# A change to a kernel

A Trainium2 kernel in Tile. Each change is traced through the code before it is run; then its result is given, and at the end why.

## The reference

~~~python
import jax, jax.numpy as jnp
from jax import lax
import numpy as np
D_MODEL = 1024
BATCH = 1
SEQ = 2048
DEPTH = 1
CHUNK = 64
D_POOL = D_MODEL // 2
POOL_WINDOWS = (2, 4, 8, 16)
N_POOL_GROUPS = len(POOL_WINDOWS)
POOL_GROUP_DIM = D_POOL // N_POOL_GROUPS
D_ATTN = D_MODEL - D_POOL
N_HEADS = 8
HEAD_DIM = D_ATTN // N_HEADS
LEFT_CHUNKS = 8
BAND = LEFT_CHUNKS + 1
REL_MAX = 128
REL_MIN = CHUNK - 1
N_REL = REL_MIN + REL_MAX + 1
D_FF = 4 * D_MODEL
D_IN = D_POOL + 3 * D_ATTN
N_MOD = 6
ALPHA = (2.0 * DEPTH) ** 0.25
BETA = (8.0 * DEPTH) ** -0.25
LN_EPS = 1e-5
MASK_VALUE = -1e30
kernel_name = "hybrid_pool_chunkattn_deepnorm_adaln"
def layer_norm(x, g, b):
    x32 = x.astype(jnp.float32)
    mu = jnp.mean(x32, axis=-1, keepdims=True)
    var = jnp.mean(jnp.square(x32 - mu), axis=-1, keepdims=True)
    y = (x32 - mu) * lax.rsqrt(var + LN_EPS)
    return (y * g.astype(jnp.float32) + b.astype(jnp.float32)).astype(x.dtype)
def pool_mixer(u, w_pool, pool_scale):
    S = u.shape[1]
    u32 = u.astype(jnp.float32)
    cs = jnp.pad(jnp.cumsum(u32, axis=1), ((0, 0), (1, 0), (0, 0)))
    t = jnp.arange(S)
    outs = []
    for g, w in enumerate(POOL_WINDOWS):
        lo, hi = g * POOL_GROUP_DIM, (g + 1) * POOL_GROUP_DIM
        start = jnp.maximum(t + 1 - w, 0)
        count = (t + 1 - start).astype(jnp.float32)
        window_sum = cs[:, 1:, lo:hi] - cs[:, start, lo:hi]
        pooled = window_sum / count[None, :, None] - u32[..., lo:hi]
        outs.append(jnp.einsum('bsc,cd->bsd', pooled.astype(u.dtype), w_pool[g]))
    return jnp.concatenate(outs, axis=-1) * pool_scale
def chunked_attention(q, k, v, rel_bias):
    B, S, H, Dh = q.shape
    NC = S // CHUNK
    qc = q.reshape(B, NC, CHUNK, H, Dh)
    pad = ((0, 0), (LEFT_CHUNKS, 0), (0, 0), (0, 0), (0, 0))
    kc = jnp.pad(k.reshape(B, NC, CHUNK, H, Dh), pad)
    vc = jnp.pad(v.reshape(B, NC, CHUNK, H, Dh), pad)
    band_idx = jnp.arange(NC)[:, None] + jnp.arange(BAND)[None, :]
    kb = kc[:, band_idx].reshape(B, NC, BAND * CHUNK, H, Dh)
    vb = vc[:, band_idx].reshape(B, NC, BAND * CHUNK, H, Dh)
    scores = jnp.einsum('bnqhd,bnkhd->bnhqk', qc, kb).astype(jnp.float32) * (Dh ** -0.5)
    q_pos = jnp.arange(CHUNK) + LEFT_CHUNKS * CHUNK
    k_pos = jnp.arange(BAND * CHUNK)
    rel = jnp.clip(q_pos[:, None] - k_pos[None, :], -REL_MIN, REL_MAX) + REL_MIN
    bias = rel_bias.astype(jnp.float32)[:, rel]
    valid = jnp.repeat(band_idx >= LEFT_CHUNKS, CHUNK, axis=1)
    scores = jnp.where(valid[None, :, None, None, :], scores + bias[None, None], MASK_VALUE)
    probs = jax.nn.softmax(scores, axis=-1).astype(v.dtype)
    out = jnp.einsum('bnhqk,bnkhd->bnqhd', probs, vb)
    return out.reshape(B, S, H * Dh)
def setup_inputs(seed: int = 0) -> dict:
    key = jax.random.key(seed)
    ks = jax.random.split(key, 16)
    f32 = jnp.float32
    nrm = lambda k, shape, s: jax.random.normal(k, shape, f32) * s
    return {
        "x": nrm(ks[0], (BATCH, SEQ, D_MODEL), 1.0),
        "c": nrm(ks[1], (BATCH, D_MODEL), 1.0),
        "w_ada": nrm(ks[2], (DEPTH, D_MODEL, N_MOD * D_MODEL), 0.1 * D_MODEL ** -0.5),
        "b_ada": nrm(ks[3], (DEPTH, N_MOD * D_MODEL), 0.02),
        "w_in": nrm(ks[4], (DEPTH, D_MODEL, D_IN), D_MODEL ** -0.5),
        "w_pool": nrm(ks[5], (DEPTH, N_POOL_GROUPS, POOL_GROUP_DIM, POOL_GROUP_DIM), POOL_GROUP_DIM ** -0.5),
        "pool_scale": 1.0 + nrm(ks[6], (DEPTH, D_POOL), 0.1),
        "rel_bias": nrm(ks[7], (DEPTH, N_HEADS, N_REL), 0.1),
        "w_out": nrm(ks[8], (DEPTH, D_MODEL, D_MODEL), BETA * D_MODEL ** -0.5),
        "ln1_g": 1.0 + nrm(ks[9], (DEPTH, D_MODEL), 0.02),
        "ln1_b": nrm(ks[10], (DEPTH, D_MODEL), 0.02),
        "w_ff1": nrm(ks[11], (DEPTH, D_MODEL, D_FF), D_MODEL ** -0.5),
        "w_ff2": nrm(ks[12], (DEPTH, D_FF, D_MODEL), BETA * D_FF ** -0.5),
        "ln2_g": 1.0 + nrm(ks[13], (DEPTH, D_MODEL), 0.02),
        "ln2_b": nrm(ks[14], (DEPTH, D_MODEL), 0.02),
    }
def reference(x, c, w_ada, b_ada, w_in, w_pool, pool_scale, rel_bias, w_out,
              ln1_g, ln1_b, w_ff1, w_ff2, ln2_g, ln2_b):
    B, S, _ = x.shape
    c_act = jax.nn.silu(c)
    for l in range(DEPTH):
        mod = jnp.einsum('bd,de->be', c_act, w_ada[l]) + b_ada[l]
        sh1, sc1, g1, sh2, sc2, g2 = [m[:, None, :] for m in jnp.split(mod, N_MOD, axis=-1)]
        h = x * (1.0 + sc1) + sh1
        proj = jnp.einsum('bsd,de->bse', h, w_in[l])
        u = proj[..., :D_POOL]
        q, k, v = jnp.split(proj[..., D_POOL:], 3, axis=-1)
        q = q.reshape(B, S, N_HEADS, HEAD_DIM)
        k = k.reshape(B, S, N_HEADS, HEAD_DIM)
        v = v.reshape(B, S, N_HEADS, HEAD_DIM)
        y_pool = pool_mixer(u, w_pool[l], pool_scale[l])
        y_attn = chunked_attention(q, k, v, rel_bias[l])
        y = jnp.einsum('bse,ed->bsd', jnp.concatenate([y_pool, y_attn], axis=-1), w_out[l])
        x = layer_norm(ALPHA * x + (1.0 + g1) * y, ln1_g[l], ln1_b[l])
        h = x * (1.0 + sc2) + sh2
        f = jnp.square(jax.nn.relu(jnp.einsum('bsd,df->bsf', h, w_ff1[l])))
        f = jnp.einsum('bsf,fd->bsd', f, w_ff2[l])
        x = layer_norm(ALPHA * x + (1.0 + g2) * f, ln2_g[l], ln2_b[l])
    return x
_drawn_inputs = setup_inputs
def setup_inputs(seed=0):
    import zlib
    import numpy as np
    out = dict(_drawn_inputs(seed))
    spreads = {}
    factors = {'rel_bias': 8.0, 'ln1_g': 2.735, 'ln1_b': 2.763, 'ln2_g': 2.75, 'ln2_b': 2.873}
    for name, (base, spread) in spreads.items():
        noise = np.random.default_rng([zlib.crc32(name.encode()), seed]).standard_normal(out[name].shape)
        drawn = base * np.exp(spread * noise) if base else spread * noise
        out[name] = __import__('jax').numpy.asarray(drawn.astype(out[name].dtype))
    for name, factor in factors.items():
        out[name] = (out[name] * factor).astype(out[name].dtype)
    return out
~~~

## The kernel

This version passes the check below. Parts that the changes do not touch are left out, as marked.

~~~python
from contextlib import ExitStack
import concourse.bass as bass
import concourse.tile as tile
from concourse import mybir
from concourse._compat import with_exitstack
from concourse.masks import make_identity
F32 = mybir.dt.float32
F32R = mybir.dt.float32r
AF = mybir.ActivationFunctionType
ALU = mybir.AluOpType
T, D, H, DH, NF = 2048, 1024, 8, 64, 4096
ALPHA = 2.0 ** 0.25
EPS = 1e-5
WINDOWS = (2, 4, 8, 16)
BIG = 1e30
V_C, V_SH1, V_SC1, V_SH2, V_SC2, V_G, V_B, V_PS, V_CNT = 0, 8, 16, 24, 32, 40, 48, 56, 60
NV = 60 + 64
@with_exitstack
def trunk_layer(ctx: ExitStack, tc: tile.TileContext, xT, x, wada1, wada2, vecs, rows, win, wpT, wout,
                bias, w1, w2, out):
    nc = tc.nc
    PS, DR = bass.MemoryType.PSUM, bass.MemoryType.DRAM
    ctx.enter_context(tc.manual_schedule())
    const = ctx.enter_context(tc.tile_pool(name="const", bufs=1))
    stream = ctx.enter_context(tc.tile_pool(name="stream", bufs=1))
    dram = ctx.enter_context(tc.tile_pool(name="scratch", bufs=1, space=DR))
    yS = [dram.tile([8, 128, 8, 128], F32, name=f"yS{i}") for i in range(2)]
    kS = [dram.tile([64, 2, 512], F32R, name=f"kS{i}") for i in range(8)]
    vS = [dram.tile([128, 4, 2, 128], F32R, name=f"vS{i}") for i in range(4)]
    woS = dram.tile([4, 128, 1024], F32, name="woS")
    gS = [dram.tile([1, 1024], F32, name=f"gS{i}") for i in range(2)]
    hS = dram.tile([128, 8, 1024], F32, name="hS")
    xS = [dram.tile([1024, 1024], F32, name=f"xS{i}") for i in range(2)]
    ident = const.tile([128, 128], F32, name="ident")
    make_identity(nc, ident)
    ones = const.tile([128, 1], F32, name="ones")
    nc.vector.memset(ones, 1.0)
    mhalf = const.tile([128, 1], F32, name="mhalf")
    nc.gpsimd.memset(mhalf, -0.5)
    vec = const.tile([128, NV], F32, name="vec")
    nc.sync.dma_start(vec, vecs)
    mod1 = const.tile([128, 8, 2], F32, name="mod1")
    mods = const.tile([128, 2, 8], F32, name="mods")
    small = ctx.enter_context(tc.tile_pool(name="small", bufs=2))
    def split(hl_h, hl_l, src, low):
        nc.scalar.copy(hl_h, src)
        low.tensor_sub(hl_l, src, hl_h.bitcast(F32))
    class Stream:
        def __init__(self):
            self.items, self.raw, self.hl = [], {}, {}
            self.n_dma = self.n_split = 0
        def add(self, src, low, mul=None, dst=None):
            self.items.append((src, low, mul, dst))
            return len(self.items) - 1
        def dma_to(self, i):
            while self.n_dma <= min(i, len(self.items) - 1):
                r = stream.tile([128, 1024], F32, name="raw", tag="raw", bufs=2)
                nc.sync.dma_start(r, self.items[self.n_dma][0])
                self.raw[self.n_dma] = r
                self.n_dma += 1
        def split_to(self, i):
            for _ in self.split_some(i):
                pass
        def split_some(self, i):
            while self.n_split <= min(i, len(self.items) - 1):
                j = self.n_split
                self.n_split += 1
                self.dma_to(j)
                r = self.raw.pop(j)
                _, low, mul, dst = self.items[j]
                if mul is not None:
                    mul(r)
                hl = dst() if dst else stream.tile([128, 2, 1024], F32R, name="hl", tag="hl", bufs=3)
# ... lines 74 to 78 left out
        def get(self, i, ahead=2):
            if ahead is not None:
                self.split_to(i + ahead)
            return self.hl.pop(i)
    st = Stream()
    FIRST = ("A0", "V0", "U0")
    ORDER = [["A1", "U1", "A2", "V1", "A3", "U2", "A4", "V2", "A5", "U3", "A6", "V3", "A7"],
             ["A0", "V0", "A1", "U2", "A2", "V1", "A3", "U3", "A4", "V2", "A5", "A6", "V3", "A7", "U0", "U1"]]
    PAIRS = ((0, "V3", "A7"), (1, "A0", "V0"), (1, "U0", "U1"))
# ... lines 88 to 92 left out
    late = {}
# ... lines 94 to 101 left out
                def mul(r, n=n):
                    r3 = r.rearrange("p (k c) -> p k c", k=2)
                    nc.vector.tensor_mul(r3, r3, late["g2"][:, None, n * 512:n * 512 + 512].to_broadcast([128, 2, 512]))
# ... lines 105 to 107 left out
    bigp = tc.tile_pool(name="big", bufs=1, side="right")
    big = bigp.__enter__()
    hT = big.tile([128, 2, 8, 1024], F32R, name="hT", tag="big")
    e = small.tile([128, 8], F32, name="e")
    cs = const.tile([128, 8], F32, name="cs")
# ... lines 113 to 118 left out
    psL = tc.tile_pool(name="psL", bufs=1, space=PS)
    psR = tc.tile_pool(name="psR", bufs=1, space=PS, side="right")
    pp, pr = psL.__enter__(), psR.__enter__()
    def dbank():
        return pp.tile([128, 512], F32, name="d", tag="d", bufs=3)
    def wide(tag):
        return (pr if tag == "S" else pp).tile([128, 1024], F32, name=tag, tag=tag, bufs=1)
    def narrow(w=512):
        return pr.tile([128, w], F32, name="pv", tag="pv", bufs=1)
    adap = tc.tile_pool(name="ada", bufs=1)
    ada = adap.__enter__()
    NF0 = len(FIRST)
    wf = ada.tile([128, 2, 8, NF0, 128], F32R, name="wf")
# ... lines 132 to 135 left out
    def load0(k):
        wr = ada.tile([128, NF0, 128], F32, name="wr", bufs=3)
        for j, name in enumerate(FIRST):
            nc.sync.dma_start(wr[:, j, :], win[where[name[0]] + int(name[1]), :, k * 128:k * 128 + 128])
        sc = ada.tile([128, 8, 128], F32, name="sc", bufs=3)
        nc.sync.dma_start(sc, wada1[8 + k])
        sh = ada.tile([128, 8, 128], F32, name="sh", bufs=3)
        nc.sync.dma_start(sh, wada1[k])
        xk = ada.tile([128, 1024], F32, name="xk", bufs=3)
        nc.sync.dma_start(xk, xT[k, :, 0:1024])
        ld[k] = (wr, sh, sc, xk)
    def low0(k):
        nc.vector.tensor_sub(hT[:, 1, k, :], ld[k][3], hT[:, 0, k, :].bitcast(F32))
    def dense0(k):
        for c in range(NF0):
            for tb in range(2):
                for i, (a, b) in enumerate(((0, 0), (1, 0), (0, 1))):
                    nc.tensor.matmul(first[c, tb], wf[:, a, k, c, :], hT[:, b, k, tb * 512:tb * 512 + 512],
                                     start=(k == 0 and i == 0), stop=(k == 7 and i == 2))
    def early0(k):
        wr, sh, sc, xk = ld[k]
        nc.gpsimd.tensor_mul(sc, sc, cs[:, :, None].to_broadcast([128, 8, 128]))
        split(wf[:, 0, k], wf[:, 1, k], wr, nc.gpsimd)
    load0(0)
    load0(1)
    early0(0)
    for k in range(8):
# ... lines 163 to 165 left out
        ac = ada.tile([128, 3, 128], F32, name="ac", bufs=2)
        for j in range(2):
            nc.vector.tensor_scalar(ac[:, j, :], sh[:, j, :], cs[:, j:j + 1], None, op0=ALU.mult)
        for j in range(2, 8):
            nc.vector.scalar_tensor_tensor(ac[:, j % 2, :], sh[:, j, :], cs[:, j:j + 1], ac[:, j % 2, :],
                                           op0=ALU.mult, op1=ALU.add)
        nc.vector.reduce_sum(ac[:, 2, :], sc.rearrange("p k c -> p c k"), axis=mybir.AxisListType.X)
        pm = wide("T")
        nc.tensor.matmul(pm[:, 0:1], ac[:, 0, :], ones, start=True, stop=False)
        nc.tensor.matmul(pm[:, 0:1], ac[:, 1, :], ones, start=False, stop=True)
        nc.tensor.matmul(pm[:, 1:2], ac[:, 2, :], ones, start=True, stop=True)
        if k:
            low0(k - 1)
# ... lines 179 to 182 left out
        nc.scalar.activation(xk, xk, AF.Identity, bias=mod1[:, k, 0:1], scale=mod1[:, k, 1:2])
        nc.scalar.copy(hT[:, 0, k, :], xk)
    low0(7)
    st.split_to(1)
    dense0(7)
    adap.__exit__(None, None, None)
    attnp = tc.tile_pool(name="attn", bufs=1)
    ap = attnp.__enter__()
    uh = ap.tile([128, 4, 16], F32, name="uh")
    nc.gpsimd.memset(uh, 0.0)
    later, clock = [], [0]
    def after(n, f):
        later.append((clock[0] + n, f))
    def tick(n=1):
        clock[0] += n
        while later and later[0][0] <= clock[0]:
            later.pop(0)[1]()
    def flush():
        while later:
            later.pop(0)[1]()
    def xr_tile():
        return ap.tile([128, 512], F32, name="xr", tag="xr", bufs=4)
    def h_pieces(tb):
        c0, cols = 1024 + tb * 512, slice(tb * 512, tb * 512 + 512)
        rs = {}
        def load(k):
            rs[k] = xr_tile()
            nc.sync.dma_start(rs[k], xT[k, :, c0:c0 + 512])
        for k in range(4):
            load(k)
        yield
        for k in range(10):
            if k < 8:
                r = rs[k]
                nc.gpsimd.tensor_scalar(r, r, mod1[:, k, 1:2], mod1[:, k, 0:1], op0=ALU.mult, op1=ALU.add)
            if 1 <= k < 9:
                nc.scalar.copy(hT[:, 0, k - 1, cols], rs[k - 1])
            if k >= 2:
                nc.vector.tensor_sub(hT[:, 1, k - 2, cols], rs.pop(k - 2), hT[:, 0, k - 2, cols].bitcast(F32))
                if k + 2 < 8:
                    load(k + 2)
            if k < 7 or k == 9:
                yield
    Qt, Kt, Vt = {}, {}, {}
    def alloc(hf, kind, idx):
        if kind == "A":
            Qt[hf, idx] = ap.tile([128, 1024], F32R, name="q", bufs=2)
            Kt[hf, idx] = kk = ap.tile([128, 2, 1536], F32R, name="k", bufs=2)
            if hf:
                for s in range(2):
                    nc.sync.dma_start(kk[64 * s:64 * s + 64, :, 0:512].bitcast(F32), kS[idx].bitcast(F32))
        elif kind == "V":
            Vt[hf, idx] = vv = ap.tile([128, 12, 2, 128], F32R, name="v", bufs=2)
            if hf:
                nc.sync.dma_start(vv[:, 0:4].bitcast(F32), vS[idx].bitcast(F32))
    def evac(hf, kind, idx, tb, ps, bank):
        cols = slice(tb * 512, tb * 512 + 512)
        if kind == "A":
# ... lines 241 to 248 left out
            nc.vector.tensor_sub(kk[64:128, 1, kc], ps[64:128], kk[64:128, 0, kc].bitcast(F32))
            def copy():
                nc.sync.dma_start(kk[0:64, :, kc].bitcast(F32), kk[64:128, :, kc].bitcast(F32))
                if hf == 0 and tb == 1:
                    nc.sync.dma_start(kS[idx].bitcast(F32), kk[64:128, :, kc].bitcast(F32))
            after(12, copy)
        elif kind == "V":
            vv = Vt[hf, idx]
            vt = ap.tile([128, 512], F32, name="vt", bufs=1)
# ... lines 258 to 269 left out
        else:
            wd = WINDOWS[idx]
            flush()
            u = ap.tile([128, 528], F32, name="u", bufs=1)
# ... lines 274 to 276 left out
            ws = [ap.tile([128, 528], F32, name=f"ws{i}", bufs=1) for i in range(2)]
            cur, lo, sh, i = u, 0, 1, 0
            while sh < wd:
# ... lines 280 to 282 left out
                for _ in range(3):
                    yield
            pl = ws[i][:, 16:528]
            for _ in range(20 - 3 * (idx + 1)):
                yield
            if hf == 0 and tb == 0:
                nc.vector.tensor_mul(cur[:, 16:32], cur[:, 16:32], vec[:, V_CNT + 16 * idx:V_CNT + 16 * idx + 16])
            nc.vector.scalar_tensor_tensor(pl, cur[:, 16:528], 1.0 / wd, u[:, 16:528], op0=ALU.mult,
                                           op1=ALU.subtract)
            after(12, lambda: nc.sync.dma_start(
                yS[hf][tb * 4:tb * 4 + 4, :, idx, :].rearrange("t p c -> p t c"),
                pl.rearrange("p (t c) -> p t c", t=4)))
    def run(g):
        for _ in g:
            pass
    done, pend = set(), []
    def both(c, name):
        for tb in range(2):
            yield from evac(0, name[0], int(name[1]), tb, first[c, tb], dbank)
    for c, name in enumerate(FIRST):
        alloc(0, name[0], int(name[1]))
        g = both(c, name)
        pend.append((g, (0, name), name[0]))
    scored, valued = [0], [0]
    def finish_evacs(n=1):
        kinds = set()
        for p in list(pend):
            if p[2] in kinds:
                continue
            kinds.add(p[2])
            if next(p[0], "end") == "end":
                pend.remove(p)
                if p[1]:
                    done.add(p[1])
    def wout_half(t, n, k, yc, ps):
        cols = slice(n * 512, n * 512 + 512)
        for i, (a, b) in enumerate(((0, 0), (0, 1), (1, 0))):
            nc.tensor.matmul(ps, yc[:, a, k, :], hT[:, b, k, cols], start=(k == 0 and i == 0), stop=(k == 7 and i == 2))
    def blocks():
        for hf in range(2):
            names = list(ORDER[hf])
            while names:
                group = [names.pop(0)]
                if names and (hf, group[0], names[0]) in PAIRS:
                    group.append(names.pop(0))
                for tb in range(2):
                    for name in group:
                        yield hf, name, tb
    def dense():
        w, open_, side = {}, [], iter(())
        for hf, name, tb in blocks():
            kind, idx = name[0], int(name[1])
            while tb == 0 and ((kind == "A" and scored[0] < 8 * (hf * 8 + idx - 1)) or (
                    kind == "V" and valued[0] < 16 * (hf * 4 + idx - 1))):
                yield "blocked"
            item = a_items[hf, name]
            if tb == 0:
                st.split_to(item)
                w[name] = st.get(item, None).rearrange("p a (k c) -> p a k c", k=8)
                alloc(hf, kind, idx)
                open_.append(item)
            prep = st.split_some(open_[0] + 2)
            if (hf, name, tb) in ((0, "V3", 1), (1, "A0", 0), (1, "A0", 1), (1, "U0", 1)):
                run(side)
                side = iter(()) if (hf, name, tb) == (1, "A0", 1) else wo_pieces(0) if name == "U0" else h_pieces(hf)
                next(side, None)
            ps = dbank()
            n = 0
            for k in range(8):
                for a, b in ((0, 0), (0, 1), (1, 0)):
                    nc.tensor.matmul(ps, w[name][:, a, k, :], hT[:, b, k, tb * 512:tb * 512 + 512],
                                     start=(n == 0), stop=(n == 23))
                    n += 1
                    yield
                if k in (2, 4, 6):
                    next(prep, None)
                if k % 2:
                    next(side, None)
            if tb:
                open_.remove(item)
            run(prep)
            pend.append((evac(hf, kind, idx, tb, ps, dbank), (hf, name) if tb else None, kind))
        run(side)
        side = wo_pieces(1)
        next(side)
        for t in range(3):
            st.split_to(yi[2])
            y3.append(st.get(yi[t], None).rearrange("p a (k c) -> p a k c", k=8))
            p3.append(dbank())
            for k in range(8):
                wout_half(t, 0, k, y3[t], p3[t])
                yield
                next(side, None)
        run(side)
    y3, p3 = [], []
    rest = [31 * 48 - 24]
    dn = dense()
    def step(n, evacs=True):
        for i in range(n):
            tick()
            if evacs:
                finish_evacs()
                if i % 2:
                    finish_evacs()
            got = next(dn, "end")
            rest[0] -= got is None
            if got == "end":
                for _ in range(n - i):
                    if evacs:
                        finish_evacs()
                    tick()
                return 0
            if got == "blocked":
                return n - i
        return 0
    def ensure(hf, name):
        while (hf, name) not in done:
            step(1)
    def extras(part, xr_tile, xa_tile):
        jobs = []
        def ada_job(v, what, k, n, box):
            def load():
                box[k, n] = xr_tile()
                c = v * 1024 + n * 512
                nc.sync.dma_start(box[k, n], wada2[k, :, c:c + 512])
            def work():
                if (k, n) == (0, 0):
                    box["xa"] = xa_tile()
                xa, r = box["xa"][:, n * 512:n * 512 + 512], box.pop((k, n))
                if k == 0:
                    nc.vector.tensor_scalar(xa, r, cs[:, 0:1], None, op0=ALU.mult)
                else:
                    nc.vector.scalar_tensor_tensor(xa, r, cs[:, k:k + 1], xa, op0=ALU.mult, op1=ALU.add)
            return load, work
        def row_job(gi, n, box):
            def load():
                box["b", n] = xr_tile()
                nc.sync.dma_start(box["b", n][0:1, :], rows[gi:gi + 1, n * 512:n * 512 + 512])
            def work():
                ps, xa = dbank(), box["xa"][:, n * 512:n * 512 + 512]
                nc.tensor.matmul(ps[0:1, :], ones, xa, start=True, stop=True)
                nc.vector.scalar_tensor_tensor(xa[0:1], ps[0:1, :], 1.0, box.pop(("b", n))[0:1, :], op0=ALU.add,
                                               op1=ALU.add)
                after(8, lambda: nc.sync.dma_start(gS[gi][:, n * 512:n * 512 + 512], xa[0:1]))
            return load, work
        def col_job(m, vb, box):
            def work():
                ps, xa = dbank(), box["xa"]
                for j in range(8):
                    nc.tensor.matmul(ps[:, j:j + 1], xa[:, j * 128:j * 128 + 128], ones, start=True, stop=True)
                nc.vector.scalar_tensor_tensor(mods[:, m, :], ps[:, 0:8], float(m), vec[:, vb:vb + 8],
                                               op0=ALU.add, op1=ALU.add)
            return (lambda: None), work
        def pool_job(g, n, box):
            def load():
                box[g, n] = xr_tile()
                nc.sync.dma_start(box[g, n], wout[g, :, n * 512:n * 512 + 512])
                if n == 0:
                    box["wp", g] = ap.tile([128, 128], F32, name="wp", bufs=2)
                    nc.sync.dma_start(box["wp", g], wpT[g])
            def scale():
                r = box[g, n]
                nc.gpsimd.tensor_scalar(r, r, vec[:, V_PS + g:V_PS + g + 1], 1.0, op0=ALU.mult, op1=ALU.mult)
            def work():
                if n == 0:
                    box["o"] = xa_tile()
                ps, o = dbank(), box["o"][:, n * 512:n * 512 + 512]
                nc.tensor.matmul(ps, box["wp", g], box.pop((g, n)), start=True, stop=True)
                nc.scalar.copy(o, ps)
                after(8, lambda: nc.sync.dma_start(woS[g, :, n * 512:n * 512 + 512], o))
            return (load, scale), ((lambda: None), work)
        for v, what in enumerate(("g1", "sh2", "sc2", "g2")):
            if (0, 1, 1, 2)[v] != part:
                continue
            box = {}
            for k in range(8):
                for n in range(2):
                    jobs.append(ada_job(v, what, k, n, box))
            if what[0] == "g":
                for n in range(2):
                    jobs.append(row_job(0 if what == "g1" else 1, n, box))
            else:
                jobs.append(col_job(0 if what == "sh2" else 1, V_SH2 if what == "sh2" else V_SC2, box))
        box = {}
        if part == 0:
            for g in range(4):
                for n in range(2):
                    jobs += pool_job(g, n, box)
        left[part] = len(jobs) + 2
        for i in range(len(jobs) + 2):
            yield
            left[part] -= 1
            if i < len(jobs):
                jobs[i][0]()
            if i >= 2:
                jobs[i - 2][1]()
    left = {}
    xa_tile = lambda: ap.tile([128, 1024], F32, name="xa", tag="xa", bufs=1)
    ex = [extras(p, xr_tile, xa_tile) for p in range(2)]
    for g in ex:
        next(g)
    units = [(hf, h, i) for hf in range(2) for h in range(8) for i in range(8)]
    PTt = ap.tile([128, 2, 6, 256], F32R, name="PT")
    for a in range(2):
        nc.gpsimd.memset(PTt[:, a, 5, 0:128].bitcast(F32), 0.0)
        nc.gpsimd.memset(PTt[:, a, 0, 128:256].bitcast(F32), 0.0)
    biases, P, ysb = {}, {}, {}
    def load_bias(hf, h):
        b = ap.tile([128, 640], F32, name="bias", bufs=2)
        nc.sync.dma_start(b, bias[h])
        biases[hf, h] = b
    def prepare_bias(hf, h):
        b = biases[hf, h]
        nc.gpsimd.tensor_scalar(b, b, -1.0, 1.0, op0=ALU.mult, op1=ALU.mult)
        nc.gpsimd.memset(b[0:64, 576:640], BIG)
        nc.gpsimd.memset(b[64:128, 0:64], BIG)
    def scores(n):
        hf, h, i = units[n]
# ... lines 501 to 503 left out
        S = wide("S")
        np_ = 2 if w > 512 else 1
        wp = w // np_
        q, k = Qt[hf, h], Kt[hf, h]
        for p in range(np_):
# ... lines 509 to 511 left out
        s = ap.tile([128, 640], F32, name="s", bufs=4)
        m = small.tile([128, 2], F32, name="m", bufs=4)
# ... lines 514 to 519 left out
    def normalise(n):
        s, m, nk = P[n]
        nc.vector.reciprocal(m[:, 1:2], m[:, 1:2])
        nc.gpsimd.tensor_scalar(s[:, 0:nk * 128], s[:, 0:nk * 128], m[:, 1:2], 1.0, op0=ALU.mult, op1=ALU.mult)
    def transposes(n):
        hf, h, i = units[n]
        s, m, nk = P.pop(n)
        e = i % 2
        t = wide("T")
        for j in range(nk):
            nc.tensor.transpose(t[:, j * 128:j * 128 + 128], s[:, j * 128:j * 128 + 128], ident)
        return t, e, nk
    def probs(t, e, nk):
        lo = e + 5 - nk
        src = t[:, 0:nk * 128].rearrange("p (j q) -> p j q", j=nk)
        oh = PTt[:, 0, lo:lo + nk, e * 128:e * 128 + 128]
        ol = PTt[:, 1, lo:lo + nk, e * 128:e * 128 + 128]
        nc.scalar.copy(oh, src)
        nc.vector.tensor_sub(ol, src, oh.bitcast(F32))
    def values(n):
        hf, h, i = units[n]
        gi = hf * 8 + i
        lo = 4 - min(gi, 4)
        pv = narrow(256)
        v = Vt[hf, h // 2]
        tot = 2 * (6 - lo)
        c = 0
        for sl in range(lo, 6):
            for a in range(2):
                nc.tensor.matmul(pv, v[:, i + sl, h % 2, :], PTt[:, a, sl, :], start=(c == 0), stop=(c == tot - 1))
                c += 1
        return pv
    def combine(n, pv):
        hf, h, i = units[n]
        if i == 0:
            ysb[hf, h] = ap.tile([64, 1024], F32, name="y", bufs=1)
        yl = ap.tile([64, 256], F32, name="yl", bufs=1)
        y = ysb[hf, h]
        nc.scalar.copy(yl, pv[64:128])
        nc.vector.tensor_add(y[:, i * 128:i * 128 + 256], pv[0:64], yl)
        if i == 6:
            def store():
                nc.sync.dma_start(yS[hf][:, (h % 2) * 64:(h % 2) * 64 + 64, 4 + h // 2, :].rearrange("t p c -> p t c"),
                                  y.rearrange("p (t c) -> p t c", t=8))
            after(12, store)
    grow = []
    def wo_pieces(n):
        if n == 0:
            run(ex[1])
            flush()
            grow.append(xa_tile())
            nc.sync.dma_start(grow[0], gS[0].to_broadcast([128, 1024]))
        cols = slice(n * 512, n * 512 + 512)
        rs = {}
        def load(k):
            rs[k] = xr_tile()
            nc.sync.dma_start(rs[k], (woS[k] if k < 4 else wout[k])[:, cols])
        for k in range(4):
            load(k)
        yield
        for k in range(8):
            r = rs.pop(k)
            nc.vector.tensor_mul(r, r, grow[0][:, cols])
            split(hT[:, 0, k, cols], hT[:, 1, k, cols], r, nc.vector if k % 2 else nc.gpsimd)
            if k + 4 < 8:
                load(k + 4)
            yield
    NU = len(units)
    load_bias(0, 0)
# ... lines 589 to 591 left out
    LA = 3
    debt = 0.0
    for n in range(-LA, NU + 2):
        m = n + LA
        if m < NU:
            hf, h, i = units[m]
            if i == 0:
                ensure(hf, f"A{h}")
                flush()
            if i == 3 and m + 5 < NU:
                load_bias(*units[m + 5][:2])
            if i == 5 and m + 3 < NU:
                prepare_bias(*units[m + 3][:2])
            scores(m)
            scored[0] = m + 1
        if 0 <= m - 1 < NU:
            normalise(m - 1)
        if n < 0:
            step(4)
            continue
        debt += 15 * 48 / 64.0 if n < 64 else max(rest[0] - debt, 0) / max(NU + 1 - n, 1)
        quota = min(int(debt), 16)
        debt -= quota
        debt += step(quota // 2, False)
        t = transposes(n) if n < NU else None
        pv = None
        if 2 <= n and n % 2 == 0:
            hf, h, i = units[n - 2]
            if i == 0:
# ... lines 621 to 623 left out
        if t:
            probs(*t)
        if pv is not None:
            combine(n - 2, pv)
        if n < NU:
            debt += step(quota - quota // 2)
        if n < 46 or 72 <= n < 114:
            part, until = (0, 46) if n < 46 else (1, 114)
            if left[part] >= until - n or not any(p[2] != "U" for p in pend):
                next(ex[part], None)
    while step(1) or pend:
        pass
    run(dn)
    flush()
    attnp.__exit__(None, None, None)
    h2p = ctx.enter_context(tc.tile_pool(name="h2", bufs=1))
    h2 = h2p.tile([128, 2, 8, 1024], F32R, name="h2")
    rowp = ctx.enter_context(tc.tile_pool(name="rows", bufs=1))
    def row(src, name):
        r = rowp.tile([128, 1024], F32, name=name, tag=name)
        nc.sync.dma_start(r, src.to_broadcast([128, 1024]))
        return r
    ln = ctx.enter_context(tc.tile_pool(name="ln", bufs=1))
    xt = {}
    def load_x(t):
        xt[t] = ln.tile([128, 1024], F32, name="xt", bufs=2)
        nc.sync.dma_start(xt[t], x[t * 128:t * 128 + 128, :])
    load_x(0)
    load_x(1)
    ag = row(rows[2:3], "r1")
    ab = row(rows[3:4], "r2")
    nc.gpsimd.tensor_scalar(ag, ag, ALPHA, 1.0, op0=ALU.mult, op1=ALU.mult)
    nc.gpsimd.tensor_scalar(ab, ab, ALPHA, 1.0, op0=ALU.mult, op1=ALU.mult)
    a2 = const.tile([128, 8], F32, name="a2")
    b2 = const.tile([128, 8], F32, name="b2")
    nc.vector.tensor_mul(a2, vec[:, V_G:V_G + 8], mods[:, 1, :])
    nc.vector.tensor_mul(b2, vec[:, V_B:V_B + 8], mods[:, 1, :])
    nc.vector.tensor_add(b2, b2, mods[:, 0, :])
    def norm(z, n):
        s6 = small.tile([128, 2, 6], F32, name="s6", bufs=3)
        for i in range(2):
            nc.vector.bn_stats(s6[:, i, :], z[:, i * 512:i * 512 + 512])
        mv = small.tile([128, 4], F32, name="mv", bufs=3)
        nc.vector.bn_aggr(mv[:, 0:2], s6)
        nc.gpsimd.tensor_scalar(mv[:, 1:2], mv[:, 1:2], EPS, 1.0, op0=ALU.add, op1=ALU.mult)
        nc.gpsimd.tensor_tensor(mv[:, 2:3], mv[:, 1:2], mhalf, op=ALU.pow)
        nc.gpsimd.tensor_scalar(mv[:, 3:4], mv[:, 0:1], mv[:, 2:3], -1.0, op0=ALU.mult, op1=ALU.mult)
        nc.scalar.activation(n, z, AF.Identity, bias=mv[:, 3:4], scale=mv[:, 2:3])
    ex.append(extras(2, lambda: ln.tile([128, 512], F32, name="r", bufs=3),
                     lambda: ln.tile([128, 1024], F32, name="xa", bufs=1)))
    n_tiles = {}
    def ln1_tail(t):
        n = n_tiles.pop(t)
        pt = wide("S" if t % 2 and t < 15 else "T")
        for k in range(8):
            nc.tensor.transpose(pt[:, k * 128:k * 128 + 128], n[:, k * 128:k * 128 + 128], ident)
        h = ln.tile([128, 8, 128], F32, name="h", bufs=1)
        for k in range(8):
            nc.scalar.activation(h[:, k, :], pt[:, k * 128:k * 128 + 128], AF.Identity, bias=b2[:, k:k + 1],
                                 scale=a2[:, k:k + 1])
        if t < 8:
            cols = slice(t * 128, t * 128 + 128)
            split(h2[:, 0, :, cols], h2[:, 1, :, cols], h, nc.vector)
        else:
            nc.sync.dma_start(hS[:, :, (t - 8) * 128:(t - 7) * 128], h)
        yield
        nc.gpsimd.tensor_mul(n, n, ag)
        nc.gpsimd.tensor_add(n, n, ab)
        nc.sync.dma_start(xS[t // 8][(t % 8) * 128:(t % 8) * 128 + 128, :], n)
    def residual(t, n, ps):
        cols = slice(n * 512, n * 512 + 512)
        z = xt[t]
        nc.vector.scalar_tensor_tensor(z[:, cols], z[:, cols], ALPHA, ps, op0=ALU.mult, op1=ALU.add)
    def ln1_head(t):
        n_tiles[t] = ln.tile([128, 1024], F32, name="n", bufs=3)
        norm(xt.pop(t), n_tiles[t])
        if t + 2 < 16:
            load_x(t + 2)
    s3 = wide("S")
    q3 = [s3[:, 0:512], s3[:, 512:1024], narrow()]
    for t in range(3):
        for k in range(8):
            wout_half(t, 1, k, y3[t], q3[t])
        if t < 2:
            residual(t, 0, p3[t])
            st.split_to(yi[3 + t])
    for t in range(3):
        if t == 2:
            residual(t, 0, p3[t])
        residual(t, 1, q3[t])
        ln1_head(t)
    late["h2"] = h2
    slots = sorted([(t, 0) for t in range(3, 16)] + [(6, 1), (13, 1)])
    tails = {s: u for u, s in enumerate(slots)}
    for t in range(3, 16):
        yc = st.get(yi[t]).rearrange("p a (k c) -> p a k c", k=8)
        for n in range(2):
            ps = dbank()
            for k in range(8):
                wout_half(t, n, k, yc, ps)
            residual(t, n, ps)
            tail = ln1_tail(tails[t, n]) if (t, n) in tails else ()
            for _ in tail:
                if n:
                    break
        ln1_head(t)
        run(tail)
        for _ in range(2 if t < 14 else 0):
            next(ex[2], None)
        tick(12)
        if t == 12:
            run(ex[2])
            flush()
            late["g2"] = row(gS[1], "r0")
    bigp.__exit__(None, None, None)
    ffp = ctx.enter_context(tc.tile_pool(name="ff", bufs=1, side="right"))
    l2g = row(rows[4:5], "r1")
    l2b = row(rows[5:6], "r2")
    psR.__exit__(None, None, None)
    pf, turn = [ctx.enter_context(tc.tile_pool(name="psF0", bufs=1, space=PS, side="right"))], [0]
    def fbank():
        i = turn[0] % 8
        turn[0] += 1
        return pf[i >= 3].tile([128, 512], F32, name="f", tag="f", bufs=(3, 5)[i >= 3])
    fT = ffp.tile([128, 2, 4, 1024], F32R, name="fT")
    acc = ffp.tile([128, 8, 1024], F32, name="acc")
    todo = []
    def background():
        if todo:
            todo.pop(0)()
    def load_acc(b, t):
        nc.sync.dma_start(acc[:, t, :], xS[b][t * 128:t * 128 + 128, :])
    outs, lns = {}, {}
    def stats(t, z, halves=(0, 1)):
        if 0 in halves:
            lns[t] = (small.tile([128, 2, 6], F32, name="s6", bufs=3), small.tile([128, 4], F32, name="mv", bufs=3))
        s6, mv = lns[t]
        for i in halves:
            nc.vector.bn_stats(s6[:, i, :], z[:, i * 512:i * 512 + 512])
        if 1 in halves:
            nc.vector.bn_aggr(mv[:, 0:2], s6)
            nc.gpsimd.tensor_scalar(mv[:, 1:2], mv[:, 1:2], EPS, 1.0, op0=ALU.add, op1=ALU.mult)
            nc.gpsimd.tensor_tensor(mv[:, 2:3], mv[:, 1:2], mhalf, op=ALU.pow)
    def ln2(t, halves=1):
        mv = lns.pop(t)[1]
        outs[t] = n = ln.tile([128, 1024], F32, name="n", bufs=3)
        parts = [slice(i * 1024 // halves, (i + 1) * 1024 // halves) for i in range(halves)]
        for c in parts:
            nc.vector.scalar_tensor_tensor(n[:, c], acc[:, t, c], mv[:, 0:1], l2g[:, c], op0=ALU.subtract,
                                           op1=ALU.mult)
        yield None
        for c in parts:
            nc.vector.scalar_tensor_tensor(n[:, c], n[:, c], mv[:, 2:3], l2b[:, c], op0=ALU.mult, op1=ALU.add)
            yield c
    def ln2_wide(t):
        mv = lns.pop(t)[1]
        outs[t] = n = ln.tile([128, 1024], F32, name="n", bufs=3)
# ... lines 781 to 790 left out
    def put(b, t):
        nc.sync.dma_start(out[b * 1024 + t * 128:b * 1024 + t * 128 + 128, :], outs.pop(t))
    def ff2(b, c, bank, t, n, j, w):
        for k in range(2):
            tk = slice(t * 128, t * 128 + 128)
            for i, (p, q) in enumerate(((0, 0), (0, 1), (1, 0))):
                nc.tensor.matmul(bank, fT[:, p, 2 * j + k, tk], w[:, q, k, :],
                                 start=(j == 0 and k == 0 and i == 0), stop=(j == 1 and k == 1 and i == 2))
    def add(t, n, bank):
        cols = slice(n * 512, n * 512 + 512)
        nc.vector.tensor_add(acc[:, t, cols], acc[:, t, cols], bank)
    hr = {}
    def load_h(k):
        hr[k] = ln.tile([128, 1024], F32, name="xt", bufs=2)
        nc.sync.dma_start(hr[k], hS[:, k, :])
    def split_h(k):
        split(h2[:, 0, k, :], h2[:, 1, k, :], hr.pop(k), nc.vector)
        if k + 2 < 8:
            load_h(k + 2)
    for t in range(8):
        load_acc(0, t)
    for b in range(2):
        for c in range(8):
            for f in range(4):
                w = st.get(f_items[b, c, "1", f]).rearrange("p a (k c) -> p a k c", k=8)
                for tb in range(2):
# ... lines 817 to 823 left out
                    r = ln.tile([128, 512], F32, name="r", bufs=3)
# ... lines 825 to 829 left out
                    if (b, c, f, tb) == (0, 0, 1, 0):
                        psL.__exit__(None, None, None)
                        pf.append(ctx.enter_context(tc.tile_pool(name="psF1", bufs=1, space=PS)))
# ... lines 833 to 855 left out
                    def back(t):
                        def go():
                            if t < 8:
                                stats(t, acc[:, t, :])
                            if 1 <= t <= 8:
                                run(ln2(t - 1))
                            if t >= 2:
                                load_acc(1, t - 2)
                                put(0, t - 2)
                        return go
# ... lines 866 to 869 left out
                def finish(t):
                    cols = next(fin[t], None)
                    if cols:
                        r0 = b * 1024 + t * 128
                        nc.sync.dma_start(out[r0:r0 + 128, cols], outs[t][:, cols])
# ... lines 875 to 887 left out
_OUT = (2048, 1024)
def kernel(x, c, w_ada, b_ada, w_in, w_pool, pool_scale, rel_bias, w_out, ln1_g, ln1_b, w_ff1, w_ff2,
# ... lines 890 to 907 left out
    rows = np.stack([ba[2048:3072], ba[5120:6144], ln1_g, ln1_b, ln2_g, ln2_b])
# ... lines 909 to 927 left out
    args = [nc.dram_tensor(f"in_{n}_dram", v.shape, F32, kind="ExternalInput").ap() for n, v in arrays.items()]
    args.append(nc.dram_tensor("out_0_dram", _OUT, F32, kind="ExternalOutput").ap())
# ... lines 930 to 934 left out
~~~

## The check

Each version is built for the chip and then run in the instruction-level simulator with its race detector on. The run must end, and the outputs must be finite and agree with the reference within bounds. A version can fail by a data race, a semaphore race, a deadlock, NaN or inf, wrong values, a read of memory that it has not written, or a refusal by the build. The simulator fills memory that was never written with NaN and refuses most reads of bytes that still belong to an earlier tile. Tile gives a tile its slot at its first write; tiles of one tag take their slots in the order in which the code first writes them, while other ready work may be reordered; a deadlock over slots is found when the kernel is built.

## Change 1, to the kernel above

~~~diff
--- before.py
+++ after.py
@@ -27,8 +27,8 @@
     yS = [dram.tile([8, 128, 8, 128], F32, name=f"yS{i}") for i in range(2)]
     kS = [dram.tile([64, 2, 512], F32R, name=f"kS{i}") for i in range(8)]
     vS = [dram.tile([128, 4, 2, 128], F32R, name=f"vS{i}") for i in range(4)]
-    woS = dram.tile([4, 128, 1024], F32, name="woS")
-    gS = [dram.tile([1, 1024], F32, name=f"gS{i}") for i in range(2)]
+    woS = dram.tile([8, 128, 1024], F32, name="woS")
+    gS = dram.tile([1, 1024], F32, name="gS")
     hS = dram.tile([128, 8, 1024], F32, name="hS")
     xS = [dram.tile([1024, 1024], F32, name=f"xS{i}") for i in range(2)]
     ident = const.tile([128, 128], F32, name="ident")
@@ -190,6 +190,8 @@
     ap = attnp.__enter__()
     uh = ap.tile([128, 4, 16], F32, name="uh")
     nc.gpsimd.memset(uh, 0.0)
+    square = ap.tile([128, 128], F32, name="square")
+    nc.gpsimd.memset(square, 1.0)
     later, clock = [], [0]
     def after(n, f):
         later.append((clock[0] + n, f))
@@ -318,6 +320,7 @@
         cols = slice(n * 512, n * 512 + 512)
         for i, (a, b) in enumerate(((0, 0), (0, 1), (1, 0))):
             nc.tensor.matmul(ps, yc[:, a, k, :], hT[:, b, k, cols], start=(k == 0 and i == 0), stop=(k == 7 and i == 2))
+            yield
     def blocks():
         for hf in range(2):
             names = list(ORDER[hf])
@@ -370,8 +373,7 @@
             y3.append(st.get(yi[t], None).rearrange("p a (k c) -> p a k c", k=8))
             p3.append(dbank())
             for k in range(8):
-                wout_half(t, 0, k, y3[t], p3[t])
-                yield
+                yield from wout_half(t, 0, k, y3[t], p3[t])
                 next(side, None)
         run(side)
     y3, p3 = [], []
@@ -415,15 +417,18 @@
                     nc.vector.scalar_tensor_tensor(xa, r, cs[:, k:k + 1], xa, op0=ALU.mult, op1=ALU.add)
             return load, work
         def row_job(gi, n, box):
+            p = 128 if gi == 0 else 1
             def load():
                 box["b", n] = xr_tile()
-                nc.sync.dma_start(box["b", n][0:1, :], rows[gi:gi + 1, n * 512:n * 512 + 512])
+                b = rows[gi:gi + 1, n * 512:n * 512 + 512]
+                nc.sync.dma_start(box["b", n][0:p, :], b.to_broadcast([p, 512]) if gi == 0 else b)
             def work():
                 ps, xa = dbank(), box["xa"][:, n * 512:n * 512 + 512]
-                nc.tensor.matmul(ps[0:1, :], ones, xa, start=True, stop=True)
-                nc.vector.scalar_tensor_tensor(xa[0:1], ps[0:1, :], 1.0, box.pop(("b", n))[0:1, :], op0=ALU.add,
+                nc.tensor.matmul(ps[0:p, :], ones if gi else square, xa, start=True, stop=True)
+                nc.vector.scalar_tensor_tensor(xa[0:p], ps[0:p, :], 1.0, box.pop(("b", n))[0:p, :], op0=ALU.add,
                                                op1=ALU.add)
-                after(8, lambda: nc.sync.dma_start(gS[gi][:, n * 512:n * 512 + 512], xa[0:1]))
+                if gi:
+                    after(8, lambda: nc.sync.dma_start(gS[:, n * 512:n * 512 + 512], xa[0:1]))
             return load, work
         def col_job(m, vb, box):
             def work():
@@ -433,23 +438,27 @@
                 nc.vector.scalar_tensor_tensor(mods[:, m, :], ps[:, 0:8], float(m), vec[:, vb:vb + 8],
                                                op0=ALU.add, op1=ALU.add)
             return (lambda: None), work
-        def pool_job(g, n, box):
+        def wo_job(k, n, box):
+            cols = slice(n * 512, n * 512 + 512)
             def load():
-                box[g, n] = xr_tile()
-                nc.sync.dma_start(box[g, n], wout[g, :, n * 512:n * 512 + 512])
-                if n == 0:
-                    box["wp", g] = ap.tile([128, 128], F32, name="wp", bufs=2)
-                    nc.sync.dma_start(box["wp", g], wpT[g])
+                box[k, n] = xr_tile()
+                nc.sync.dma_start(box[k, n], wout[k, :, cols])
+                if k < 4 and n == 0:
+                    box["wp", k] = ap.tile([128, 128], F32, name="wp", bufs=2)
+                    nc.sync.dma_start(box["wp", k], wpT[k])
             def scale():
-                r = box[g, n]
-                nc.gpsimd.tensor_scalar(r, r, vec[:, V_PS + g:V_PS + g + 1], 1.0, op0=ALU.mult, op1=ALU.mult)
+                r = box[k, n]
+                if k < 4:
+                    nc.gpsimd.tensor_scalar(r, r, vec[:, V_PS + k:V_PS + k + 1], 1.0, op0=ALU.mult, op1=ALU.mult)
+                else:
+                    nc.gpsimd.tensor_mul(r, r, box["xa"][:, cols])
             def work():
-                if n == 0:
-                    box["o"] = xa_tile()
-                ps, o = dbank(), box["o"][:, n * 512:n * 512 + 512]
-                nc.tensor.matmul(ps, box["wp", g], box.pop((g, n)), start=True, stop=True)
-                nc.scalar.copy(o, ps)
-                after(8, lambda: nc.sync.dma_start(woS[g, :, n * 512:n * 512 + 512], o))
+                r = box.pop((k, n))
+                if k < 4:
+                    ps = dbank()
+                    nc.tensor.matmul(ps, box["wp", k], r, start=True, stop=True)
+                    nc.vector.tensor_mul(r, ps, box["xa"][:, cols])
+                after(8, lambda: nc.sync.dma_start(woS[k, :, cols], r))
             return (load, scale), ((lambda: None), work)
         for v, what in enumerate(("g1", "sh2", "sc2", "g2")):
             if (0, 1, 1, 2)[v] != part:
@@ -463,11 +472,10 @@
                     jobs.append(row_job(0 if what == "g1" else 1, n, box))
             else:
                 jobs.append(col_job(0 if what == "sh2" else 1, V_SH2 if what == "sh2" else V_SC2, box))
-        box = {}
         if part == 0:
-            for g in range(4):
+            for k in range(8):
                 for n in range(2):
-                    jobs += pool_job(g, n, box)
+                    jobs += wo_job(k, n, box)
         left[part] = len(jobs) + 2
         for i in range(len(jobs) + 2):
             yield
@@ -562,24 +570,20 @@
                 nc.sync.dma_start(yS[hf][:, (h % 2) * 64:(h % 2) * 64 + 64, 4 + h // 2, :].rearrange("t p c -> p t c"),
                                   y.rearrange("p (t c) -> p t c", t=8))
             after(12, store)
-    grow = []
     def wo_pieces(n):
-        if n == 0:
-            run(ex[1])
-            flush()
-            grow.append(xa_tile())
-            nc.sync.dma_start(grow[0], gS[0].to_broadcast([128, 1024]))
+        run(ex[0])
+        run(ex[1])
+        flush()
         cols = slice(n * 512, n * 512 + 512)
         rs = {}
         def load(k):
             rs[k] = xr_tile()
-            nc.sync.dma_start(rs[k], (woS[k] if k < 4 else wout[k])[:, cols])
+            nc.sync.dma_start(rs[k], woS[k, :, cols])
         for k in range(4):
             load(k)
         yield
         for k in range(8):
             r = rs.pop(k)
-            nc.vector.tensor_mul(r, r, grow[0][:, cols])
             split(hT[:, 0, k, cols], hT[:, 1, k, cols], r, nc.vector if k % 2 else nc.gpsimd)
             if k + 4 < 8:
                 load(k + 4)
@@ -609,7 +613,7 @@
         if n < 0:
             step(4)
             continue
-        debt += 15 * 48 / 64.0 if n < 64 else max(rest[0] - debt, 0) / max(NU + 1 - n, 1)
+        debt += 15 * 48 / 64.0 if n < 64 else max(rest[0] - debt, 0) / max(NU - n, 1)
         quota = min(int(debt), 16)
         debt -= quota
         debt += step(quota // 2, False)
@@ -627,8 +631,8 @@
             combine(n - 2, pv)
         if n < NU:
             debt += step(quota - quota // 2)
-        if n < 46 or 72 <= n < 114:
-            part, until = (0, 46) if n < 46 else (1, 114)
+        if n < 54 or 72 <= n < 114:
+            part, until = (0, 54) if n < 54 else (1, 114)
             if left[part] >= until - n or not any(p[2] != "U" for p in pend):
                 next(ex[part], None)
     while step(1) or pend:
@@ -703,7 +707,7 @@
     q3 = [s3[:, 0:512], s3[:, 512:1024], narrow()]
     for t in range(3):
         for k in range(8):
-            wout_half(t, 1, k, y3[t], q3[t])
+            run(wout_half(t, 1, k, y3[t], q3[t]))
         if t < 2:
             residual(t, 0, p3[t])
             st.split_to(yi[3 + t])
@@ -720,7 +724,7 @@
         for n in range(2):
             ps = dbank()
             for k in range(8):
-                wout_half(t, n, k, yc, ps)
+                run(wout_half(t, n, k, yc, ps))
             residual(t, n, ps)
             tail = ln1_tail(tails[t, n]) if (t, n) in tails else ()
             for _ in tail:
@@ -734,7 +738,7 @@
         if t == 12:
             run(ex[2])
             flush()
-            late["g2"] = row(gS[1], "r0")
+            late["g2"] = row(gS, "r0")
     bigp.__exit__(None, None, None)
     ffp = ctx.enter_context(tc.tile_pool(name="ff", bufs=1, side="right"))
     l2g = row(rows[4:5], "r1")
~~~

### Trace

1. The hunks, in order.
 - `woS` grows from 4 to 8 blocks of [128, 1024]. `gS` becomes a single [1, 1024] DRAM tile.
 - `square`, [128, 128] of 1.0, is added to pool `ap` and set by GpSimd.
 - `wout_half` becomes a generator with three yields per call. `dense` uses `yield from`; the two later callers use `run(...)`.
 - `row_job` for `gi == 0` works on 128 partitions (`rows` broadcast, `square` as stationary operand) and stores nothing to `gS`.
 - `pool_job` becomes `wo_job` for k = 0..7. It uses tag `xr` for load, result and store, and reads `box["xa"]`.
 - `box = {}` before the pool jobs is removed, and 16 `wo_job` calls replace 8.
 - `wo_pieces` loses `grow` and the multiply, and reads only `woS`.
 - The divisor `NU + 1 - n` becomes `NU - n`; the window of part 0 goes from `n < 46` to `n < 54`.
 - `row(gS[1], "r0")` becomes `row(gS, "r0")`.

2. `wout_half`: does every caller still issue its matmuls? `yield from wout_half(...)` and both `run(wout_half(...))` drain the generator, so 3 matmuls are issued per k everywhere. In `dense` the last part now yields 3·8·3 = 72 times. The blocks yield (13 + 16)·48 = 1392, and 1392 + 72 = 1464 = 31·48 − 24, which is `rest`. The divisor is 1 at n = NU − 1, guarded by `max`. Pacing is consistent.

3. The broadcast row: `nc.tensor.matmul(ps[0:p, :], ones if gi else square, xa, ...)`. With p = 128 the product square.T @ xa puts each column sum on all 128 partitions. It is one bank of 512 fp32, all operands fp32. `square` is written by `nc.gpsimd.memset(square, 1.0)` before the extras are made. The VectorE op reads one PSUM operand and two SBUF operands starting at partition 0, and overwrites `xa` after the matmul that reads it, a dependency Tile tracks. The result is 1 + g1 on every partition. Legal and right.

4. The shared `box`: can the key `(k, n)` of `ada_job` meet that of `wo_job`? Ada entries are 0..15, with work at iterations 2..17. Row entries are 16, 17, with work at 18, 19. `wo_job` q (= 2k + n) has entries 18 + 2q and 19 + 2q: load at 18 + 2q, scale at 20 + 2q, work at 21 + 2q. The last ada pop is at 17 and the first `wo_job` load at 18. The first read of the finished `xa`, in `work` for q = 0 at 21, follows the row work at 18 and 19. No clash.

5. The values: for k < 4, `nc.vector.tensor_mul(r, ps, box["xa"][:, cols])` gives (wp.T @ scaled wout)·(1 + g1). For k ≥ 4, GpSimd multiplies two SBUF tiles. `wo_pieces` then splits without a multiply. All 8·2 pieces of `woS` are written before `run(ex[0])` and `flush()` end, so the reads of `woS` find data. The numbers agree with the previous form.

6. The length of part 0: jobs are 16 + 2 + 16·2 = 50, so `left[0]` is 52. Formerly it was 16 + 2 + 16 + 2 = 36 with a window of 46. At most one `next(ex[part], None)` occurs per n, and the test `left[part] >= until - n` forces it from `left = 54 - n` on. All 52 trips therefore end by n = 53, before part 1 can start at n = 72. Since one trip happens per n, the last trip cannot come before n = 51. Trip i runs at n = i, i + 1 or i + 2.

7. Who else takes tag `xr` in that stretch? `xr_tile` has `bufs=4`. `h_pieces` does `for k in range(4): load(k)`, four first writes on the sync queue before any of the four is consumed. `dense` starts it at `(0, "V3", 1)` with `next(side, None)`. The question is at which n that happens.

8. Step count to that block. `PAIRS` holds `(0, "V3", "A7")`, so eleven names (22 blocks) precede it, plus V3 tb 0 and A7 tb 0: 24 blocks, 576 yields. The generator enters the block at call 577. The calls are 20 in `step(20)` before the loop, 3·4 = 12 for n < 0, then 720/64 = 11.25 per n, plus those made by `ensure`. Without the last, call 577 is reached during n = 48 (32 + 11.25·49 ≈ 583 by its end).
 `ensure(0, "A6")` at m = 48, n = 45, demands that eleven names, 528 yields, and an evacuation are done. About 48 more follow, a little over four trips of n. The block is thus entered around n = 48 to 50.
 Can "blocked" delay it? A7 needs `scored[0] >= 48`, met at n = 44; yields before A7 end at 552, later than that. V3 needs `valued[0] >= 32`; the line that sets `valued` is left out, but values for unit 32 are issued near n = 34, while V3 begins near n = 45. No delay past n = 50 shows.

9. State of `xr` then. Take entry at n = 49 with trips at n = i + 2: trips up to i = 46 have run. q = 13 (load 44, work 47) is loaded and not stored. q = 14 (load 46, work 49) is just loaded. For an entry one trip earlier or later the picture is alike: the load of q comes at 18 + 2q, its store only after the work at 21 + 2q, so from trip 18 to trip 51 at least one `wo_job` tile is always open. Trip 51 is at n = 51 or later.
 So two tiles of four are held, and `h_pieces` asks for four at once. Its third and fourth loads likely need the slots of q = 13 and q = 14.

10. What frees those slots? The last accessor of q = 13 is `after(8, lambda: nc.sync.dma_start(woS[k, :, cols], r))`, emitted only after a later `next(ex[0])`, thus behind the waiting `xT` loads on the same sync queue. The load likely waits for the release, the release waits for the store, and the store stands after the load in the order that `tc.manual_schedule()` takes from the code.
 Could the store overtake? If ready work were reordered freely, the GpSimd multiply and the store of q = 13 need no further `xr` slot and could go first. Against that, the code keeps emission order strict around slots. `flush()` precedes `u = ap.tile(..., bufs=1)` and puts pending stores ahead of the reuse of one-slot tiles; another `flush()` follows `ensure(hf, f"A{h}")`, ahead of `scores`. `dense` yields "blocked" until the old readers are emitted. Nothing of the kind stands before `h_pieces`, and a `flush()` there would not help, because trips 47 and 49 have not queued their stores.

11. Was this absent before? The old part 0 ended by n = 45: its last `xr` tile was popped into a matmul, with the store coming from tag `xa`. `h_pieces(0)` then began with all four slots free of open users. The shift to 54, and the store now taken from `r`, create the overlap. Part 1 starts at n = 72, after `h_pieces(1)`, so it has no such overlap; `wo_pieces` first drains `ex[0]` and `ex[1]`.

12. Remaining places. `row(gS, "r0")` uses the tile itself, as `gS[1]` was, and both halves are stored by `gi == 1` before `flush()`. `square` adds 512 bytes per partition to `ap`. The second `flush()` in `wo_pieces(1)` only emits stores whose producers were already issued.

13. Weighing. Arithmetic, keys and DRAM order hold. The one fault is the tag `xr`: four loads of `h_pieces(0)` around n = 49, while one or two `wo_job` tiles stay open until stores emitted later on the same queue. It does not depend on run-time timing, only on emission order. The forecast is a deadlock over slots found at the build; the doubt is how far the scheduler may move the later stores forward.

Verdict before the run: it deadlocks (chance of passing: 20 in 100).

### Result

The version passed the check.

## Why change 1 passed

A near version produced NaN or inf:

~~~text
NonfiniteError: woS_79 has 65536 nan elements, 100%
~~~

From that version to this one:

~~~diff
--- before.py
+++ after.py
@@ -572,4 +572,5 @@
             after(12, store)
     def wo_pieces(n):
+        run(ex[0])
         run(ex[1])
         flush()
@@ -631,6 +632,6 @@
         if n < NU:
             debt += step(quota - quota // 2)
-        if n < 46 or 72 <= n < 114:
-            part, until = (0, 46) if n < 46 else (1, 114)
+        if n < 54 or 72 <= n < 114:
+            part, until = (0, 54) if n < 54 else (1, 114)
             if left[part] >= until - n or not any(p[2] != "U" for p in pend):
                 next(ex[part], None)
~~~

The weakest place is the length of part 0. It now has 16 + 2 + 32 = 50 entries and `left[0]` = 52 trips, at most one per `n`. `if n < 54` with `left[part] >= until - n` forces the last trip by n = 53, before part 1 starts at 72. `run(ex[0])` then has nothing left to issue, and `flush()` emits any pending stores before `wo_pieces` reads `woS`.

The near version had only n = 0..45, so 46 trips, and no `run(ex[0])`. Trips 46 to 51 never ran. The work for (k, n) = (6, 1), (7, 0), (7, 1) falls at trips 47, 49, 51, so those pieces of `woS` were never stored. `wo_pieces(0)` loads 128 × 512 = 65536 elements per piece; the message's 65536 NaN elements, 100%, fit the load of `woS[7, :, 0:512]`. The rule, that unwritten memory holds NaN, comes from the check's text.

For tag `xr`, the overlap with `h_pieces(0)` is real by count, yet the build accepted it. The first two tiles of `h_pieces` are released by GpSimd, ScalarE and VectorE work, so the third and fourth loads can take their slots and need not wait for the pending `woS` stores.

On a chip. No chip run of this version is shown, and a pass in the simulator leaves that open.

The trace in hindsight. Step 10 went wrong. It held that the store `nc.sync.dma_start(woS[k, :, cols], r)` stays behind the waiting `xT` loads on the sync queue, "in the order that `tc.manual_schedule()` takes from the code". The printed line `ctx.enter_context(tc.manual_schedule())` does fix that order. The check's text says that other ready work may be reordered, but under that line the store, though it needs no further `xr` slot, cannot pass those loads. What it missed is that the loads do not need the slots of the two open tiles: the first two tiles of `h_pieces` are released by GpSimd, ScalarE and VectorE work that waits for neither the third nor the fourth load, and those loads can take their slots. So no cycle forms. Step 13 inherits the error. Step 3 has a smaller slip: the `scalar_tensor_tensor` of `row_job` reads `ps` from PSUM and one SBUF operand, the `rows` piece, with an immediate 1.0; `xa` is only written. Its conclusion stands.

The counts in step 6 hold, and steps 5 and 6 close the risk that the near version met. The overlap of step 11 is in the passing version, without harm in this run.

To carry over. When a job list paced by a loop window grows, count its trips against the window and check that a drain precedes the reader. For a suspected slot deadlock, check whether any tile of that tag can be released by work that neither depends on the waiting first write nor stands behind it in its engine's fixed order, before calling it a cycle.
